# A change to a kernel

A Trainium2 kernel in Tile. Each change is traced through the code before it is run; then its result is given, and at the end why.

## The inputs

From the reference program:

~~~python
D_MODEL = 1024
BATCH = 1
SEQ = 512
DEPTH = 1
DEC_BATCH = 8
DEC_SEQ = 1
PAST_LEN = 2048
PAGE_SIZE = 128
HEAD_DIM = 64
NSA_WIDTH = D_MODEL // 2
NSA_HEADS = NSA_WIDTH // HEAD_DIM
NSA_GROUPS = 2
NSA_REP = NSA_HEADS // NSA_GROUPS
CMP_BLOCK = 32
CMP_STRIDE = 16
CMP_HIDDEN = 128
SEL_BLOCK = 64
SEL_TOPN = 16
WINDOW = 512
FORCE_BONUS = 1.0e4
DIFF_WIDTH = D_MODEL - NSA_WIDTH
DIFF_VDIM = 2 * HEAD_DIM
DIFF_HEADS = DIFF_WIDTH // DIFF_VDIM
MIX_WIDTH = NSA_WIDTH + DIFF_WIDTH
D_FF = ((8 * D_MODEL // 3 + 255) // 256) * 256
CONV_W = 3
ROPE_THETA = 10000.0
Q_BLOCK = 128
RMS_EPS = 1e-6
ATTN_SCALE = 1.0 / math.sqrt(HEAD_DIM)
KV_W = NSA_GROUPS * HEAD_DIM
SPLITS = (NSA_WIDTH, KV_W, KV_W, KV_W, KV_W, KV_W, KV_W, NSA_HEADS * 3,
          DIFF_HEADS * 2 * HEAD_DIM, DIFF_HEADS * 2 * HEAD_DIM, DIFF_WIDTH)
IN_WIDTH = NSA_WIDTH + 6 * KV_W + NSA_HEADS * 3 + 2 * DIFF_HEADS * 2 * HEAD_DIM + DIFF_WIDTH
kernel_name = "nsa_diffattn_parallel_convffn_step"
~~~

The reference program's inputs, by name, type and shape:

~~~text
x_prompt: float32 [1, 512, 1024]
x_sample: float32 [8, 1, 1024]
cache_cmp_k: float32 [1, 160, 128, 2, 64]
cache_cmp_v: float32 [1, 160, 128, 2, 64]
cache_sel_k: float32 [1, 160, 128, 2, 64]
cache_sel_v: float32 [1, 160, 128, 2, 64]
cache_diff_k: float32 [1, 160, 128, 4, 2, 64]
cache_diff_v: float32 [1, 160, 128, 4, 128]
cache_win_k: float32 [1, 8, 512, 2, 64]
cache_win_v: float32 [1, 8, 512, 2, 64]
state_ffn_conv: float32 [1, 8, 2, 5632]
page_table: int32 [8, 16]
attn_norm: float32 [1, 1024]
w_in: float32 [1, 1024, 2840]
cmp_pos_k: float32 [1, 32, 64]
cmp_w1_k: float32 [1, 2048, 128]
cmp_w2_k: float32 [1, 128, 64]
cmp_pos_v: float32 [1, 32, 64]
cmp_w1_v: float32 [1, 2048, 128]
cmp_w2_v: float32 [1, 128, 64]
lambda_q1: float32 [1, 64]
lambda_k1: float32 [1, 64]
lambda_q2: float32 [1, 64]
lambda_k2: float32 [1, 64]
subln_g: float32 [1, 128]
w_out: float32 [1, 1024, 1024]
ffn_norm: float32 [1, 1024]
w_up: float32 [1, 1024, 5632]
conv_w: float32 [1, 3, 5632]
conv_b: float32 [1, 5632]
w_down: float32 [1, 2816, 1024]
final_norm: float32 [1024]
~~~

## The kernel

This version passes the check below. Parts that the changes do not touch are left out, as marked.

~~~python
import numpy as np
import concourse.bacc as bacc
import concourse.bass as bass
import concourse.tile as tile
from concourse import mybir
from concourse.bass_utils import run_bass_kernel_spmd
F32 = mybir.dt.float32
F32R = mybir.dt.float32r
BF16 = mybir.dt.bfloat16
I32 = mybir.dt.int32
AF = mybir.ActivationFunctionType
OP = mybir.AluOpType
AX = mybir.AxisListType
PSUM = bass.MemoryType.PSUM
D = 1024
S = 512
B = 8
NT = S + B
# ... lines 19 to 24 left out
NP = FF // 128
# ... lines 26 to 32 left out
(T_SK, T_SV, T_WK, T_WV) = (10, 11, 12, 13)
# ... lines 34 to 37 left out
OUT_TILES = [T_CK, T_CV, T_SK, T_SV, T_WK, T_WV] + list(T_DK) + list(T_DV)
def _constants():
# ... lines 40 to 73 left out
    for k, a in c.items():
        off[k] = (n, a.shape[1])
        cols.append(a.astype(f))
# ... lines 77 to 93 left out
def _pack(i):
# ... lines 95 to 97 left out
    a["xT"] = x.T.reshape(KT, 128, NT)
# ... lines 99 to 102 left out
    tiles = [None] * T_G
    tiles[T_CK], tiles[T_CV], tiles[T_SK], tiles[T_SV] = ck, cv, sk, sv
    tiles[T_WK], tiles[T_WV] = wk, wv
# ... lines 106 to 108 left out
        tiles[T_Q[r]] = q0[:, :, r].reshape(D, 128)
        tiles[T_DQ[r]] = dq[:, r * 128:(r + 1) * 128]
        tiles[T_DK[r]] = dk[:, r * 128:(r + 1) * 128]
        tiles[T_DV[r]] = dv[:, r * 128:(r + 1) * 128]
    a["w_in"] = np.stack([_ktiles(t) for t in tiles])
    wo = f["w_out"].reshape(D, D)
    wo = np.concatenate([wo[:512].reshape(2, 4, 64, D).transpose(1, 0, 2, 3).reshape(512, D), wo[512:]], 0)
    a["w_out"] = np.stack([_ktiles(wo[:, m * 128:(m + 1) * 128]) for m in range(8)])
    wu = f["w_up"].reshape(D, 2, NP, 128)
    a["w_up"] = np.stack([_ktiles(wu[:, s, j]) for j in range(NP) for s in range(2)])
# ... lines 119 to 125 left out
    for kv in "kv":
        w1 = f["cmp_w1_" + kv].reshape(2, 2, 8, 64, 128)
        a["w1" + kv] = w1.transpose(0, 1, 3, 2, 4).reshape(2, 128, 1024)
        cmp.append(f["cache_cmp_" + kv].reshape(NPOOL, 8, 2, 8, 2, 64)
# ... lines 130 to 158 left out
def _unpack(r):
# ... lines 160 to 163 left out
    P, Q = slice(0, S), slice(S, NT)
# ... lines 165 to 167 left out
    for s, lead, n in ((P, (1, 1, S), S), (Q, (1, B, 1), B)):
        out += [small(t, s).reshape(lead + (2, 64)) for t in range(4)]
        out += [dcat(6, s).reshape(lead + (4, 2, 64)), dcat(10, s).reshape(lead + (4, 128))]
        if s is P:
            out += [small(t, s).reshape(lead + (2, 64)) for t in (4, 5)]
            out.append(pc)
        else:
            out.append(r["swk"].transpose(0, 2, 1).reshape(1, B, WIN, 2, 64))
            out.append(r["swv"].transpose(0, 2, 1, 3).reshape(1, B, WIN, 2, 64))
            out.append(sc)
# ... lines 178 to 189 left out
        self.t, self.eng, self.of = None, None, None
class Slot:
    def __init__(self, ring):
# ... lines 193 to 195 left out
        if n:
            self.needs.append(ring.slots[n - 1].got)
        ring.slots.append(self)
class Ring:
    def __init__(self, size):
        self.size, self.slots = size, []
# ... lines 202 to 206 left out
class Issue:
    AFTER = {"pe": 0.22, "act": 0.06, "dve": 0.08, "pool": 0.1, "dma": 2.0, None: 0.0}
# ... lines 209 to 222 left out
    def spawn(self, gen, prio=5, t=0.0, eng=None):
# ... lines 224 to 232 left out
        self.procs.append(p)
        self.step(p)
    def step(self, p):
        up, self.cur = self.cur, p
        try:
            while True:
# ... lines 239 to 244 left out
                elif isinstance(r, Slot):
                    p["wait"] = list(r.needs)
                elif isinstance(r, float):
# ... lines 248 to 257 left out
    def ready(self, p):
        for e in list(p["wait"]):
# ... lines 260 to 263 left out
            if e.of is not None:
                p["after"].append((e.of, t - e.t))
# ... lines 266 to 274 left out
    def urgency(self, p, o, t):
        if self.plan is None:
            return t + 0.01 * (p["prio"](t) if callable(p["prio"]) else p["prio"])
        return self.plan.get((p["name"], p["k"]), t) + (self.STICK * self.turn(p) if o[0] == "pe" else 0.0)
    def turn(self, p):
        return self.TURN.get(self.last + self.KIND.get(p["gen"].__name__, "r"), 0.0)
    def run(self):
        while self.procs:
            ready = []
            for p in list(self.procs):
# ... lines 285 to 291 left out
                o = min(ops, key=lambda o: self.start(p, o) + o[1]) if isinstance(ops, list) else ops
                ready.append((self.start(p, o), p, o))
# ... lines 294 to 299 left out
            first = min(ready, key=lambda x: x[0])
            t, p, o = min((x for x in ready if x[2][0] == first[2][0] and x[0] <= first[0] + self.IDLE),
                          key=lambda x: (self.urgency(x[1], x[2], x[0]), x[0], x[1]["name"]))
# ... lines 303 to 305 left out
            if o[0] == "pe":
                end += self.turn(p)
# ... lines 308 to 311 left out
            if p["of"] is not None:
                p["after"].append((p["of"], (self.AFTER[p["eng"]] if p["eng"] != o[0] else 0.0) + p["pause"]))
            n = len(self.done)
            self.done.append((p["name"], p["k"], o[0], t, end, p["after"]))
# ... lines 316 to 337 left out
def _build(tc, T, plan, last):
    nc = tc.nc
    te, ve, se, ge, sy = nc.tensor, nc.vector, nc.scalar, nc.gpsimd, nc.sync
# ... lines 341 to 349 left out
        ve.scalar_tensor_tensor(out=out, in0=a, scalar=s, in1=b, op0=o0, op1=o1, **kw)
# ... lines 351 to 373 left out
        acc = 0.0
# ... lines 375 to 382 left out
    ROLE = {"acc": (0, 1, 2, 3), "m": (4, 5), "k": (6, 7), "s": (0, 1, 7, 2), "o": (3,), "v": (6,)}
    turn = dict.fromkeys(ROLE, 0)
    def ps(role):
        b = ROLE[role][turn[role] % len(ROLE[role])]
        turn[role] += 1
# ... lines 388 to 399 left out
    raw, prep = {}, {}
    def load_w(pool, key, src, n=1024):
        raw[key] = pool("wr", [128, 1024], F32, 3)
        sy.dma_start(out=raw[key][:, :n], in_=src)
    def prep_w(key, eng=None, n=1024):
        prep[key] = whl(n)
        split(*prep[key], raw[key][:, :n], eng)
    numbers = {}
    def page(dst, src, i):
# ... lines 409 to 414 left out
        sy.dma_start(out=dst, in_=src[bass.ds(numbers[k][i - k], 1)].rearrange("o p f -> (o p) f"))
    def rms(pool, ssq, n, nt=NT):
# ... lines 417 to 432 left out
        ve.tensor_scalar(out=y.bitcast(I32), in0=v.bitcast(I32), scalar1=-0.5, scalar2=float(0x5f3759df),
                         op0=OP.mult, op1=OP.add)
# ... lines 435 to 440 left out
        for j0 in range(0, nb, 4):
# ... lines 442 to 446 left out
            out.append(q)
# ... lines 448 to 458 left out
    P = Pool(tc, "P", side="right")
    zst = {t: P(f"z{t}", [128, NT]) for t in (T_SK, T_SV, T_WK, T_WV) + T_DK + T_DV}
    Sd = P("Sd", [128, NB + 8])
    Sn = P("Sn", [128, 2])
    fac = P("fac", [128, 16])
    qu = [P(f"qu{r}", [128, NT]) for r in range(4)]
    pch = {kv: P("ph" + kv, [128, 8, 2, 68], F32R) for kv in "kv"}
# ... lines 466 to 480 left out
    ORDER = list(T_DQ) + list(T_Q) + [T_G, T_CK, T_CV, T_SK, T_WK] + list(T_DK) + [T_SV, T_WV] + list(T_DV)
# ... lines 482 to 484 left out
    ge.memset(Qzd, 0.0)
    ge.memset(Qcd, 0.0)
# ... lines 487 to 490 left out
    sy.dma_start(out=nrm, in_=T["norms"])
    xr = {}
    def load_x(k):
        if k % 2 == 0:
            xr[k] = KR("kp", [128, 1040], F32, NK)
            xr[k + 1] = xr[k]
        sy.dma_start(out=xr[k][:, NT * (k % 2):NT * (k % 2) + NT], in_=T["xT"][k])
    t0, t1, t2 = ORDER[:3]
    for t in (t0, t1):
        raw[t] = X("wr", [128, 1024], F32, 3)
        prep[t] = whl(1024)
    halves = [slice(0, 512), slice(512, 1024)]
    load_x(0)
    sy.dma_start(out=raw[t0][:, halves[0]], in_=wsrc(t0)[:, halves[0]])
    load_x(1)
    sy.dma_start(out=raw[t0][:, halves[1]], in_=wsrc(t0)[:, halves[1]])
    for k in range(2, KT):
        load_x(k)
    sy.dma_start(out=raw[t1], in_=wsrc(t1))
    load_w(X, t2, wsrc(t2))
    sy.dma_start(out=ptt, in_=T["pt"])
    sy.dma_start(out=cst, in_=T["cst"])
    sy.dma_start(out=cosT, in_=T["cos"])
    sy.dma_start(out=sinT, in_=T["sin"])
    sy.dma_start(out=cst1, in_=T["cst1"])
    sy.dma_start(out=lamt, in_=T["lam"].to_broadcast([128, 256]))
    sy.dma_start(out=pos.rearrange("p a b c -> p (a b c)"), in_=T["pos"])
    def x_at(k):
        return xr[k][:, NT * (k % 2):NT * (k % 2) + NT]
# ... lines 520 to 522 left out
    def w_parts(t, c):
        h, l = prep[t]
        split(h[:, c], l[:, c], raw[t][:, c])
    tt(ge, rstd, x_at(0), x_at(0), OP.mult)
    for k in range(1, 4):
        sq = X("tmp", [128, NT], F32, 2)
        tt(ge, sq, x_at(k), x_at(k), OP.mult)
        tt(ge, rstd, rstd, sq, OP.add)
# ... lines 531 to 536 left out
    split(*prep[t1], raw[t1])
# ... lines 538 to 544 left out
    Q = Issue(plan)
# ... lines 546 to 550 left out
    def E(*key):
        return ev.setdefault(key, Event())
    def used(ring, n, t=None):
        slots = [ring.slot() for _ in range(n)]
# ... lines 555 to 565 left out
    def f_sub(out, a, b, n):
        return [("dve", tdve(n), lambda: sub(ve, out, a, b)), ("pool", tpool2(n), lambda: sub(ge, out, a, b))]
    def f_copy3(out, in_, n):
        return f_copy(out, in_, n) + [("pool", tcopy(n), lambda: ge.tensor_copy(out=out, in_=in_))]
    def f_copy(out, in_, n):
        return [("act", tact(n), lambda: act(out, in_)), ("dve", tdve2(n), lambda: ve.tensor_copy(out=out, in_=in_))]
    def p_setup():
        def f():
            ve.memset(cm[:, 0:S - 128], 0.0)
            ve.tensor_copy(out=cm[:, S - 128:], in_=cst1[:, 320:448])
            for t in (Qzs, Qzc, Qcn, Qcu):
                ge.memset(t, 0.0)
        yield ("dve", 0.45, f), E("memset")
        def f():
            for j in range(2):
                s = X("lamp", [128, 64])
                stt(s, lamt[:, 128 * j:128 * j + 64], 1.0, lamt[:, 128 * j + 64:128 * j + 128],
                    OP.mult, OP.mult, accum_out=lam[:, j:j + 1])
        yield ("dve", 0.5, f),
        yield ("act", 0.2, lambda: act(lam[:, 2:4], lam[:, 0:2], AF.Exp)),
        def f():
            tt(ve, lam[:, 4:5], lam[:, 2:3], lam[:, 3:4], OP.subtract)
            ve.tensor_scalar(out=lam[:, 5:6], in0=lam[:, 4:5], scalar1=float(0.8 - 0.6), scalar2=-1.0,
                             op0=OP.add, op1=OP.mult)
            stt(lam[:, 6:7], C["dm"][:, 1:2], lam[:, 5:6], C["dm"][:, 0:1], OP.mult, OP.add)
            ts(ve, lam[:, 7:8], nrm[:, 24:25], float(1.0 - (0.8 - 0.6)))
        yield ("dve", 0.7, f), E("lam")
    def p_cos(z, t, e):
        yield ("pool", tpool2(NT), lambda: tt(ge, t, z, cosT, OP.mult)), e
# ... lines 595 to 611 left out
        def f():
            q = box["q"] = X("sq", [128, 2, B], F32, 2)
            for b in range(4):
                ve.tensor_copy(out=q[32 * b:32 * b + 32, 0], in_=zs[32 * (b ^ 1):32 * (b ^ 1) + 32])
            tt(ve, q[:, 1], zs, cosT[:, c], OP.mult)
# ... lines 617 to 620 left out
        def f():
            for m in range(2):
                s = slice(64 * m, 64 * m + 64)
                ts(ve, Qcd[s, h, m:16:2], q[s, 0], SC)
        yield ("dve", 0.36, f), sl.done
        def f():
            for m in range(2):
                ve.tensor_copy(out=Qzd[:, h, m::34], in_=Qcd[:, h, m:16:2])
        yield ("dve", 0.27, f), E("Qzd", h)
    def out_z(t, z):
        sy.dma_start(out=T["zT"][OUT_TILES.index(t)], in_=z)
    def p_after(t, z, zsl):
        done = (zsl.done,) if zsl else ()
        if t in (T_CK, T_CV):
            yield from p_chunks("k" if t == T_CK else "v", z)
            yield (("dma", 0.8, lambda: out_z(t, z)), E("after", t)) + done
        elif t == T_G:
            yield from p_gate(z, done)
        elif t in T_Q:
            r = T_Q.index(t)
            yield E("memset")
            def f():
                for g in range(2):
                    s = slice(64 * g, 64 * g + 64)
                    act(Qcu[s, 4 * g + r::8], z[s, S:NT], scale=SC)
            yield ("act", 0.43, f),
            yield from p_rope(z, qr[r])
            def f():
                for g in range(2):
                    s = slice(64 * g, 64 * g + 64)
                    act(Qcn[s, 4 * g + r::8], qr[r][s, S:NT], scale=SC)
# ... lines 652 to 655 left out
                def f():
                    for dst, src in ((Qzc, Qcu), (Qzs, Qcn)):
                        for b4 in range(4):
                            ve.tensor_copy(out=dst[:, :, b4, 8 * b4:8 * b4 + 8],
                                           in_=src.rearrange("p (a b c) -> p a b c", b=4, c=8)[:, :, b4])
                yield ("dve", 1.5, f), E("Qz")
        elif t in T_DQ:
            yield from p_sample_q(T_DQ.index(t), z)
            yield from p_rope(z, dqr[T_DQ.index(t)], E("after", t), *done)
        elif t in (T_SK, T_WK) or t in T_DK:
# ... lines 666 to 678 left out
        def f():
            p = box["p"] = ps("m")
            for qb in range(4):
                te.transpose(p[:, qb * 24:(qb + 1) * 24], z[0:24, qb * 128:(qb + 1) * 128], ident[0:24, 0:24])
            te.transpose(p[0:8, 96:120], z[0:24, S:NT], ident[0:24, 0:24])
        yield (("pe", 0.55, f), sl) + done
        g8 = X("g8", [8, 24])
        def f():
            act(flat(gN), box["p"][:, 0:96])
            act(g8, box["p"][0:8, 96:120])
# ... lines 689 to 691 left out
        def f():
            p = box["p"] = ps("m")
            for b2 in range(2):
                mm(p[:, 24 * b2:24 * b2 + 24], cst1[0:8, 128 * b2:128 * b2 + 128], g8, True, True)
            mm(p[0:64, 48:72], cst1[0:8, 256:320], g8, True, True)
# ... lines 697 to 707 left out
        def f():
            ve.tensor_reduce(out=gB, in_=gt[:, 0:2].rearrange("p a (b c) -> p a c b", c=3), axis=AX.X, op=OP.add)
            ve.tensor_reduce(out=gC, in_=gt[0:64, 2].rearrange("p (b c) -> p c b", c=3), axis=AX.X, op=OP.add)
        yield ("dve", 0.4, f, PS), E("after", T_G)
    def p_chunks(kv, z):
# ... lines 713 to 723 left out
        def f():
            split(h[:, :, 64:66], l[:, :, 64:66], pos[:, "kv".index(kv)])
            ge.memset(f32(pch[kv][:, :, :, 66:68]), 0.0)
# ... lines 727 to 729 left out
    def p_wraw():
        for n in range(4, len(WSEQ)):
# ... lines 732 to 734 left out
            def f():
                if t == T_G:
                    load_w(X, t, T["w_g"].rearrange("p a b -> p (a b)"), 512)
                else:
                    load_w(X, t, T["w1k"][t[1]] if isinstance(t, tuple) else wsrc(t))
            yield ("dma", 0.8 if t == T_G else 1.5, f), sl, E("raw", n)
    def p_wprep():
        for n in range(4, len(WSEQ)):
            t = WSEQ[n]
            yield E("raw", n)
            if isinstance(t, tuple):
                h, l = (flat(x) for x in w1["k", t[1]])
            else:
# ... lines 748 to 750 left out
                h, l = prep[t] = whl(1024)
            if t == T_G:
                x, y = (a[:, 0:512].rearrange("p (a b) -> p a b", b=64) for a in (raw[t], h))
# ... lines 754 to 756 left out
            yield ("act", tact(1024), lambda: act(h, raw[t])),
            yield f_sub(l, raw[t], f32(h), 1024), E("w", n), wrslot[n].done
    def new_z(t):
        if t in T_Q:
            return qu[T_Q.index(t)], None
        if t in T_DV or t in (T_SV, T_WV):
            return zst[t], None
        return None, ZR.slot()
    def blocks(acc, t, hf, ks):
        wh, wl = prep[t]
# ... lines 767 to 784 left out
        for hf in (1, 0):
# ... lines 786 to 800 left out
                    def f():
                        if k == 0:
                            accs[hf] = ps("acc")
                        blocks(accs[hf], t, hf, [k])
# ... lines 805 to 812 left out
    def p_kload():
        for i in range(NSLOT):
            sl = kslot[i] = KS.slot()
            yield sl
            def f():
                t = KR("kp", [128, 1040], F32, NK)[:, 0:1024].rearrange("p (a b) -> p a b", b=512)
                for n in range(2):
                    page(t[:, n], T["kpg"], 2 * i + n)
                kslots[i] = t
            yield ("dma", 1.48, f), sl, E("kp", i)
# ... lines 823 to 846 left out
        def f():
            KR.close()
            RAW[0] = Pool(tc, "R0", side="right")
# ... lines 850 to 854 left out
    def p_new_scores():
        for t in T_DK + (T_SK,):
# ... lines 857 to 861 left out
        def f():
            p = box["p"] = ps("m")
            for h in range(4):
                mm(p[32 * h:32 * h + 32, 0:8], Qcd[:, h], zst[T_DK[h]][:, S:NT], True, True)
            for b2 in range(2):
                mm(p[0:32, 8 + 8 * b2:16 + 8 * b2], Qcn[:, 32 * b2:32 * b2 + 32], zst[T_SK][:, S:NT], True, True)
# ... lines 868 to 888 left out
        def f():
            ve.tensor_reduce(out=fac[:, 11:12], in_=fac[:, 6:11], axis=AX.X, op=OP.add)
            ve.reciprocal(out=fac[:, 12:13], in_=fac[:, 11:12])
            tt(ve, fac[:, 12:13], fac[:, 12:13], lam[:, 6:7], OP.mult)
# ... lines 893 to 896 left out
    def f_scale(x, s, n):
        return [("dve", tdve2(n), lambda: ts(ve, x, x, s)), ("pool", tpool(n), lambda: ts(ge, x, x, s)),
# ... lines 899 to 903 left out
        for hf in range(2):
            blocks(acc0[t0, hf], t0, hf, [k])
    for hf in range(2):
        blocks(acc0[t1, hf], t1, hf, range(KT))
    prep_w(t2)
# ... lines 909 to 911 left out
    prep_w(ORDER[3])
# ... lines 913 to 930 left out
    Q.free.update(dma=-7.0, act=-1.0, dve=-2.0, pool=-8.0)
# ... lines 932 to 970 left out
    def p_stage2():
# ... lines 972 to 975 left out
        def f():
            sy.dma_start(out=flat(w2), in_=T["w2"])
            sy.dma_start(out=w1v[0], in_=T["w1v"][0])
        yield ("dma", 1.6, f), E("w1vr", 0)
        yield ("dma", 1.5, lambda: sy.dma_start(out=w1v[1], in_=T["w1v"][1])), E("w1vr", 1)
        def f():
            ge.memset(w2p, 0.0)
            ge.memset(vcp, 0.0)
        yield ("pool", 0.6, f),
        def f():
            for g in range(2):
                ts(ve, w2p[:, g, g * 64:(g + 1) * 64], w2[:, 0], 0.5)
            ts(ve, w2v, w2[:, 1], 0.5)
            ve.tensor_scalar(out=flat(madd), in0=C["mcmp"], scalar1=-NEG, scalar2=NEG, op0=OP.mult, op1=OP.add)
# ... lines 990 to 998 left out
    def p_load():
        yield E("R0")
        for b in range(B):
            if b == 1:
                yield E("w1vr", 1)
            for n4 in range(4):
                sl = rwslot[b, n4] = RW[b % 2].slot()
                yield sl
                def f():
                    t = RAW[b % 2]("cp", [128, 4, 384], F32, 4)
                    for j in range(4):
                        page(t[:, j], T["cpg"], 128 + 16 * b + 4 * n4 + j)
                    craw[b, n4] = t
                yield ("dma", 2.5, f), sl, E("pg", b, n4)
    def p_split():
        yield E("w", NIN - 1)
        yield E("pg", 0, 0)
        for n, (b, kv, sh) in enumerate(cunits):
            sl = WH.slot()
            yield sl
            def f():
                chl[n] = whl() + (sl,)
                for a in chl[n][:2]:
                    ge.memset(f32(a[:, 1024:1028]), 0.0)
# ... lines 1023 to 1079 left out
                def f():
                    if (b4, n4) == (0, 0):
                        box["p"] = ps("k")
                    for j in range(4):
                        mm(box["p"][32 * j:32 * j + 32, n4 * 128:(n4 + 1) * 128], Qzs[:, b2, b4],
                           craw[b, n4][:, j, 256:384], b4 == 0 and n4 == 0, b4 == 3 and n4 == 3)
# ... lines 1086 to 1096 left out
        def f():
            box["x"] = Bp("hx", [128, 256], F32, 2)[:, :n]
            box["y"] = Bp("hy", [128, 256], F32, 2)[:, :n]
            act(box["x"], acc[:, :n], AF.Identity, bias=cb[:, v:v + 1])
# ... lines 1101 to 1114 left out
        def f():
            p = box["p"] = ps("m")
            for g in range(2):
                if kv == "k":
                    mm(p[:, 0:128], w2p[:, g], hg[:, g * 128:(g + 1) * 128], g == 0, g == 1)
                else:
                    mm(p[:, g * 64:(g + 1) * 64], hg[:, g * 128:(g + 1) * 128], w2v, True, True)
# ... lines 1122 to 1137 left out
                def f():
                    if i + q == 0:
                        box["p"] = ps("acc")
                    c = slice(i, i + 66)
                    mm(box["p"][:, :132].rearrange("p (a b) -> p a b", b=66), wh[:, q], x[:, q, :, c], i + q == 0, False)
                    mm(box["p"][:, :66], wl[:, q], x[:, q, 0, c], False, i + q == 8)
# ... lines 1144 to 1158 left out
            def f():
                p = box["p"] = ps("m")
                for g in range(2):
                    mm(p[:, 32 * g:32 * g + 32], w2p[:, g], hg[:, 32 * g:32 * g + 32], True, True)
# ... lines 1163 to 1167 left out
        def f():
            p = box["p"] = ps("m")
            mm(p[0:64, 0:64], hg, w2v, True, True)
        yield ("pe", 0.22, f), sl, box["sl"].done
        def f():
            for par in range(2):
                for g in range(2):
                    o = par * 64 + g * 32
                    act(vcp[o:o + 32, par, g], box["p"][g * 32:(g + 1) * 32, 0:64])
        yield ("act", 0.9, f), sl.done, E("vcp")
    def p_cmp(r):
# ... lines 1179 to 1181 left out
        def f():
            p = box["p"] = ps("m")
            for qb in range(4):
                mm(p[:, qb * 64:(qb + 1) * 64], qu[r][:, qb * 128:(qb + 1) * 128], kcp, True, True)
        yield ("pe", 0.9, f), sl, E("qu", r)
        bc = lambda ap: ap.rearrange("p (a b) -> p a b", b=2)[:, :, :, None].to_broadcast([128, 4, 2, 32])
        def f():
            s1 = box["s"] = C1("s1", [128, 4, 2, 32], F32, 1)
            tt(ve, s1, box["p"][:, 0:256].rearrange("p (a b c) -> p a b c", b=2, c=32),
               madd[:, :, None, :].to_broadcast([128, 4, 2, 32]), OP.add)
# ... lines 1192 to 1199 left out
        yield ("pool", tpool2(256), lambda: tt(ge, s1, s1, m01, OP.mult)),
        def f():
            ve.tensor_reduce(out=sm[:, 1], in_=s1.rearrange("p a b c -> p (a b) c"), axis=AX.X, op=OP.add)
            ve.tensor_scalar(out=sm[:, 1], in0=sm[:, 1], scalar1=1e-30, scalar2=None, op0=OP.max)
            ve.reciprocal(out=sm[:, 2], in_=sm[:, 1])
            s2 = sm[:, 2].rearrange("p (a b) -> p a b", b=2)
            tt(ve, s2, s2, gN[:, :, 3 * r:24:12], OP.mult)
        yield ("dve", 1.0, f),
        yield ("pool", tpool2(256), lambda: tt(ge, Pc[:, :, r], s1, bc(sm[:, 2]), OP.mult)), E("Pc", r)
# ... lines 1209 to 1270 left out
            def f():
                p = box["p"] = ps("m")
                for k in range(4):
                    te.transpose(p[:, k * 128:(k + 1) * 128], t[:, k * 128:(k + 1) * 128], ident)
            yield ("pe", 0.46, f), sl
            yield ("act", tact(512), lambda: act(t, box["p"])), sl.done, E("Sd", j)
    def p_vn():
# ... lines 1278 to 1280 left out
        for js in ((0, 1, 2, 3), (4,)):
            sl = MR.slot()
            yield sl
            def g():
                p = box["p"] = ps("m")
                for j in js:
                    te.transpose(p[0:8, (j % 4) * 128:(j % 4) * 128 + 128], zst[((T_WV,) + T_DV)[j]][:, S:NT], ident)
# ... lines 1288 to 1292 left out
        def g():
            ve.tensor_copy(out=svn, in_=zst[T_SV][:, S:NT])
# ... lines 1295 to 1373 left out
    def p_wload():
        for b in range(B):
# ... lines 1376 to 1378 left out
            def f():
                wk[b] = P(f"qu{b % 4}", [128, NT])[:, 0:WIN]
                sy.dma_start(out=wk[b], in_=T["wink"][b])
            yield ("dma", 0.8, f), sl, E("wl", b)
    def p_wstore(b):
        yield ("dma", 0.8, lambda: sy.dma_start(out=T["swk"][b], in_=wk[b])),
        yield E("wm", b)
        yield (None, 0.0, lambda: None), wkslot[b].done
    def p_window():
# ... lines 1388 to 1391 left out
        for b in range(B):
# ... lines 1393 to 1395 left out
            yield ("dve", 0.15, lambda: ve.tensor_copy(out=t[:, WIN - 1:WIN], in_=zst[T_WK][:, S + b:S + b + 1])),
            Q.spawn(p_wstore(b), -1, Q.now, "dve")
            def f():
                if b == 0:
                    box["p"] = ps("k")
                for j in range(4):
                    mm(box["p"][32 * j:32 * j + 32, 128 * b2:128 * b2 + 128], Qzs[:, b2, b4],
                       t[:, j * 128:(j + 1) * 128], b4 == 0, b4 == 3)
# ... lines 1404 to 1406 left out
    PL = {}
    units = [(x, r, (0, 1)) for r in range(4) for x in ("swd" if r < 3 else "dsw")]
    NU = len(units)
    V, pcs = {}, []
# ... lines 1411 to 1413 left out
        box = {}
        def f():
            p = box["p"] = ps("m")
            for k in range(4):
                te.transpose(p[:, k * 128:(k + 1) * 128], z[:, k * 128:(k + 1) * 128], ident)
        yield ("pe", 0.46, f), sl
        t = out()
        yield (f_out(t, lambda: box["p"], 512), sl.done) + sets
    def f_out(t, p, n):
        return [("act", tact(n), lambda: act(t, p())), ("dve", tdve(n), lambda: ve.tensor_copy(out=t, in_=p()), PS)]
    def p_values():
        for n4 in range(4):
            yield E("spl", len(cunits) - 1, n4)
        sl = WH.slot()
        yield sl
        sl.got.t = -50.0
        for (br, t), v in zip((("s", T_SV), ("w", T_WV)), whl(512)):
            V[br] = f32(v)
            yield from p_natural(zst[t], lambda: V[br], E("V", br))
    def p_pc():
        yield E("right")
        for r in range(4):
            yield E("Pc", r)
        for rp in range(2):
            sl = MR.slot()
            yield sl
            box = {}
            def f():
                p = box["p"] = ps("m")
                for qb in range(4):
                    te.transpose(p[:, qb * 128:(qb + 1) * 128],
                                 Pc[:, qb, 2 * rp:2 * rp + 2].rearrange("p a b c -> p (a b c)"), ident)
            yield ("pe", 0.46, f), sl
            yield (f_out(pcs[0][:, rp], lambda: box["p"], 512), sl.done) + ((E("pc"),) if rp else ())
    def p_switch():
        for n4 in range(4):
            yield E("spl", len(cunits) - 1, n4)
            yield E("scored", B - 1, n4)
        yield E("prod", len(cunits) - 3)
        def f():
            RAW[1].close()
            RAW[0].close()
# ... lines 1456 to 1462 stand in the diff
            yield E("Pc", r)
        yield E("prod", len(cunits) - 1)
        yield E("w2", "k", B - 1)
        def f():
            C1.close()
            PL["AT"] = Pool(tc, "AT")
        yield (None, 0.0, f), E("left")
    def p_outs():
        for t in OUT_TILES[2:]:
            yield E("after", t)
            yield ("dma", 0.8, lambda: out_z(t, zst[t])),
            yield 1.2
        yield (None, 0.0, lambda: None), E("outs")
# ... lines 1476 to 1482 stand in the diff
    wslots, vslots = {}, {}
    def v_load(i):
        t = PL["VR"]("vp", [128, 2, 640], F32, NV)
        for n in range(2):
            page(t[:, n], T["vpg"], 128 + 2 * i + n)
        vslots[i] = t
    PACKS = (0, 1), (2,), (3,)
    tpair = lambda n: n * 0.00172 + 0.02
    def p_qk(i):
        br, r, gs = units[i]
        wslot = wslots[i] = WR.slot()
        x, k = (dqr[r], zst[T_DK[r]]) if br == "d" else (qr[r], zst[T_SK if br == "s" else T_WK])
        for qs in PACKS:
            slots = [SR.slot() for _ in gs]
            yield slots[0]
            for e in slots[1].needs[:-1]:
                yield e
            box = {}
            def f():
                p = box["p"] = [ps("s") for _ in gs]
                o = 0
                for q in qs:
                    n = 128 * (q + 1)
                    for g in gs:
                        s = slice(64 * g, 64 * g + 64)
                        mm(p[g][:, o:o + n], x[s, n - 128:n], k[s, :n], True, True)
                    o += n
            yield (("pe", tpair(sum(128 * (q + 1) for q in qs)), f),) + tuple(slots)
            for g in gs:
                Q.spawn(p_exp(i, g, qs, box, slots[g], wslot), 2, Q.now, "pe")
    def p_exp(i, g, qs, box, sl, wslot):
        first = qs[0] == 0 and g == 0
        yield wslot if first else wslot.got
        xs, o = {}, 0
        for q in qs:
            n = 128 * (q + 1)
            x = xs[q] = box["p"][g][:, o:o + n]
            o += n
            def f():
                if q == 0 and g == 0:
                    W[i] = at("w", [128, 6, 4], F32, 4)
                ve.tensor_tensor_reduce(out=x, in0=x, in1=cm[:, S - n:], scale=-SC, scalar=3e38, op0=OP.add, op1=OP.min,
                                        accum_out=W[i][:, g, q:q + 1])
            yield (("dve", tdve(n), f, PS),) + ((wslot,) if first and q == 0 else ())
        for q in qs:
# ... lines 1528 to 1530 left out
            def f():
                t = at(f"p{q}", [128, n], F32, NPR[q])
                act(t, xs[q], AF.Exp, bias=W[i][:, g, q:q + 1], scale=-1.0, accum_out=W[i][:, 2 + g, q:q + 1])
                PB[i, g, q] = t, pr
            yield (("act", tact(n) + 0.28, f), pr, E("exp", i, g, q)) + ((sl.done,) if q == qs[-1] else ())
    def p_scale(i):
        br, r, gs = units[i]
        for g in gs:
            for q in range(4):
                yield E("exp", i, g, q)
            w = W[i]
            def f():
# ... lines 1543 to 1546 left out
                elif g:
# ... lines 1548 to 1575 left out
                def f():
                    p = box["p"] = ps("m")
                    for j, (k, q) in enumerate(ch):
                        te.transpose(p[:, j * 128:(j + 1) * 128], PB[i, g, q][0][:, k * 128:(k + 1) * 128], ident)
# ... lines 1580 to 1585 left out
        def f(eng):
            box["t"] = at("pt", [128, 512], F32, 6)
            if eng is se:
                act(box["t"][:, :n], box["p"][:, :n])
            else:
                eng.tensor_copy(out=box["t"][:, :n], in_=box["p"][:, :n])
# ... lines 1592 to 1597 left out
    def p_pv(i):
# ... lines 1599 to 1606 left out
        else:
            yield E("V", br)
# ... lines 1609 to 1611 left out
        for k in range(4):
# ... lines 1613 to 1616 left out
            def f():
                if first and k == 0:
                    o[0] = ps("o")
                    if br == "s":
                        for g in gs:
                            mm(o[0][half[g]], vcp[:, r % 2, g], pcs[0][:, r // 2], True, False)
                v = V["d", r] if br == "d" else V[br]
# ... lines 1624 to 1629 left out
            if k == 3:
                sets.append(E("pv", i))
            yield (("pe", tpair(n) + (tpair(512) if br == "s" and k == 0 else 0), f),) + tuple(sets)
    def p_dv(i):
# ... lines 1634 to 1637 left out
        def out():
            V["d", r] = at("dv", [128, 512], F32, 2)
            return V["d", r]
# ... lines 1641 to 1643 left out
        sl.done.t, sl.done.eng, sl.done.of = E("pv", i).t, "pe", E("pv", i).of
    oh, ol, low = {}, {}, {}
    def p_finish(i):
        br, r, gs = units[i]
        yield E("pv", i)
        yield E("outs")
        if br == "w":
            o, osl = O["s", r]
            def f():
                if r % 2 == 0:
                    low[r // 2] = P(f"ph{'kv'[r // 2]}", [128, 2, 544], F32R)
                oh[r] = A(f"q{r}", [128, NT], F32R)
                ol[r] = low[r // 2][:, r % 2, :NT]
                act(oh[r][:, :S], o)
# ... lines 1658 to 1664 left out
        def f():
            box["t"], box["q"] = at("t1", [128, S]), at("sq1", [128, S])
            act(box["q"], o, AF.Square)
# ... lines 1668 to 1670 left out
        def f():
            oh[4 + r] = A(f"dq{r}", [128, NT], F32R)
            ol[4 + r] = P(f"z{T_DK[r]}", [128, NT], F32R)
            stt(box["t"], box["t"], lam[:, 7:8], box["r"][0], OP.mult, OP.mult)
# ... lines 1675 to 1689 left out
    def p_vload():
        yield E("right")
        for i in range(64):
            sl = VS.slot()
            yield sl
            yield ("dma", 1.95, lambda: v_load(i)), sl, E("vs", i)
# ... lines 1696 to 1698 left out
    def p_win():
        yield E("kcT", 1)
        yield E("vn")
        for b in range(B):
            if b > 1:
                yield E("vb", b - 2)
            yield ("dma", 0.75, lambda: sy.dma_start(out=win(b), in_=T["winv"][b])),
            yield 5.0
            yield ("dma", 0.05, lambda: sy.dma_start(out=win(b)[127:128, 3], in_=vn[b:b + 1, 0])), E("win", b)
            yield 4.0
            yield ("dma", 0.75, lambda: sy.dma_start(out=T["swv"][b], in_=win(b))),
# ... lines 1710 to 1722 left out
            def f():
                nonlocal vb
                if x == 0:
                    vb = ps("v")
                mm(vb[0:32, 256 * x + 128:256 * x + 256], PTc[:, 32 * b2:32 * b2 + 32], vc[:, b], True, False)
# ... lines 1728 to 1735 left out
                    def f():
                        for j in range(2):
                            n = n4 + 4 * (2 * y + j)
                            for h in range(4):
                                mm(d[32 * h:32 * h + 32], Sd[:, n * 128 + 32 * h:n * 128 + 32 * h + 32],
                                   pg[:, j, h * 128:(h + 1) * 128], n4 == 0 and y == 0 and j == 0 and h > 0, False)
                    yield ("pe", 0.45, f),
                def f():
                    for j in range(4):
                        mm(s[32 * j:32 * j + 32], Ss[:, b2, 128 * n4 + 32 * j:128 * n4 + 32 * j + 32],
                           vslots[8 * b + 2 * n4 + j // 2][:, j % 2, 512:640], False, False)
                    vprog[0] += 1
                yield ("pe", 0.23, f), ev["vslot", 8 * b + 2 * n4].done, ev["vslot", 8 * b + 2 * n4 + 1].done
            def f():
                for j in range(4):
                    mm(s[32 * j:32 * j + 32], Sw[:, b2, 32 * j:32 * j + 32], wv[:, j], False, True)
# ... lines 1752 to 1760 left out
        def f():
            p = box["p"] = ps("m")
            mm(p[:, 0:32], od, C["cd"], True, True)
        yield ("pe", 0.1, f), sl
        def f():
            act(o2[:, 0], box["p"][:, 0:32])
            act(o2[:, 1], box["p"][:, 0:32], AF.Square)
# ... lines 1768 to 1780 left out
        def f():
            ez = box["ez"] = at("ez", [128, 2, 2, 64])
            for x in range(2):
                tt(ve, ez[:, x], v[:, x, 1].rearrange("p (g c) -> p g c", g=2),
                   C["mk8"][:, 2 * b4 + 2 * x:2 * b4 + 2 * x + 2, None].to_broadcast([128, 2, 64]), OP.mult)
                stt(od, v[:, x, 0], C["db"][:, b + x:b + x + 1], od, OP.mult, OP.add)
# ... lines 1787 to 1789 left out
        def f():
            p = box["p"] = ps("m")
            for x in range(2):
                mm(p[:, 4 * x:4 * x + 4], flat(box["ez"][:, x]), C["r4"], True, True)
        yield ("pe", 0.1, f), m
        def f():
            o = osm.rearrange("p (a b) -> p a b", b=8)[:, :, b:b + 2]
            tt(ve, o, o, box["p"][:, 0:8].rearrange("p (a b) -> p b a", b=4), OP.add)
        yield ("dve", 0.18, f, PS), m.done, E("half", b // 2)
    def wo(m):
        return T["w_out"][m].rearrange("p k m -> p (k m)")
    KORD = [4, 0, 5, 1, 6, 2, 7, 3]
    def out_part(acc, m, hf, ks):
        c = slice(hf * HC, (hf + 1) * HC)
        wh, wl = prep["o", m]
        for k in ks:
            s = slice(k * 128, (k + 1) * 128)
            mm(acc[:, :HC], wh[:, s], oh[k][:, c], k == KORD[0], False)
            mm(acc[:, :HC], wh[:, s], ol[k][:, c], False, False)
            mm(acc[:, :HC], wl[:, s], oh[k][:, c], False, k == KORD[-1])
    def p_wo_first():
        for e in [E("outs"), E("vn")]:
            yield e
        for m in range(2):
            for x in range(2):
                yield E("dv", 2 * m + x)
                def f():
                    raw["o", m, x] = P(f"z{T_DV[2 * m + x]}", [128, NT])[:, 0:512]
                    sy.dma_start(out=raw["o", m, x], in_=wo(m)[:, 512 * x:512 * x + 512])
                yield ("dma", 0.75, f), E("wor", m, x)
        yield E("vs", 63)
        for m in range(2):
            slots = [VS.slot() for _ in range(2)]
            for sl in slots:
                yield sl
                sl.got.t = -50.0
            h, l = prep["o", m] = [PL["VR"]("vp", [128, 2, 640], F32R, NV).rearrange("p a b -> p (a b)")[:, 0:1024]
                                   for _ in range(2)]
            for x in range(2):
                yield E("wor", m, x)
                c = slice(512 * x, 512 * x + 512)
                yield ("act", tact(512), lambda: act(h[:, c], raw["o", m, x])),
                yield (f_sub(l[:, c], raw["o", m, x], f32(h[:, c]), 512),) + ((E("wo", m),) if x else ())
    def p_wo():
        yield E("V", "w")
        sl = WH.slot()
        yield sl
        sl.got.t = -50.0
# ... lines 1838 to 1851 stand in the diff
        yield sl
        for k in KORD:
            yield E("o", k)
            if hf:
                yield E("os", k)
            def f():
                if k == KORD[0]:
                    oacc[m, hf] = ps(role)
                out_part(oacc[m, hf], m, hf, [k])
            yield (("pe", 3 * tpe(HC), f),) + ((sl,) if k == KORD[0] else ())
    def p_main():
        for e in (E("left"), E("Sw"), E("Ss", 1)):
            yield e
        yield cacc["v", B - 1].done
        for i in range(NU):
            yield from p_qk(i)
            aprog[0] += 1.0
        for hf, m in ((0, 1), (1, 0), (1, 1), (0, 2)):
            Q.spawn(p_out(m, hf, SR, "s"), 7, Q.now)
        Q.spawn(p_out(2, 1, OR, "o"), 7, Q.now)
    def p_seq(f, idx):
        def all_of():
            for i in idx:
                yield from f(i)
        g = all_of()
        g.__name__ = f.__name__
        return g
    w1slot = [RW[1].slot() for _ in range(2)]
    for sl in w1slot:
        sl.got.t = -50.0
    for f, prio in ((p_stage2(), 0), (p_load(), 0), (p_w1v(), 0), (p_split(), 1), (p_product(), 3), (p_group("k"), 2), (p_group("v"), 2), (p_scores(), 2), (p_wload(), -1), (p_window(), 1),
                    (p_turned(), 5), (p_vn(), 5), (p_nsa(0), 1), (p_nsa(1), 1), (p_cmp_sample(0), 1),
                    (p_cmp_sample(1), 1), (p_switch(), 0), (p_outs(), -3),
                    (p_vload(), 0), (p_win(), -1), (p_main(), 3),
                    (p_values(), 2), (p_pc(), 2), (p_seq(p_scale, range(NU)), 1),
                    (p_seq(p_turn, range(NU)), 1), (p_seq(p_pv, range(NU)), 0),
# ... lines 1888 to 1894 stand in the diff
    if not last:
        raise Planned(max(d[4] for d in Q.done), Q.latest())
    W0, VR = PL["W0"], PL["VR"]
    PL["AT"].close()
    Bp.close()
    F = Pool(tc, "F")
    ssq2 = F("ssq2", [128, NT])
    rst2 = F("rst2", [128, NT])
    ssy = F("ssy", [128, NT])
    cvw = F("cvw", [128, NP, 2, 4])
    stt_ = F("stt", [128, NP, 2, B, 2])
    sco = F("sco", [128, NP, 2, B, 2])
    pco = F("pco", [128, NP, 2, 2])
    FX = Pool(tc, "FX")
    gh = FX("gh", [128, KT, NT], F32R)
    gl = FX("gl", [128, KT, NT], F32R)
    x2d = nc.dram_tensor("x2", [KT, 128, NT], F32, kind="Internal").ap()
    def wu(t):
        return T["w_up"][t].rearrange("p k m -> p (k m)")
    def wload(key, src, n=1024):
# ... lines 1915 to 1921 stand in the diff
        def finish_m(m):
            x = xs[m]
            act(gh[:, m], x, scale=nrm[:, 8 + m:9 + m])
            stt(gl[:, m], x, nrm[:, 8 + m:9 + m], f32(gh[:, m]), OP.mult, OP.subtract)
            pend.append(sumsq(ssq2, x, m, x2d[m]))
# ... lines 1927 to 1959 stand in the diff
        else:
            q = F("sqf", [128, NT], F32, 1)
            tt(ge, q, x, x, OP.mult)
            tt(ge, ss, q, ss, OP.add)
        yield
        if store is not None:
# ... lines 1966 to 1971 stand in the diff
    A.close()
    H = Pool(tc, "H", side="right")
    hh = H("hh", [128, NP, NT], F32R)
    hl = H("hl", [128, NP, NT], F32R)
    UW = S + 2 + 3 * B
    CW = UW - 2
    pieces = [(m, a, min(a + 8, NP)) for m in range(8) for a in range(0, NP, 8)]
    def wd(i):
        if i < len(pieces):
            m, a, b = pieces[i]
            wload(("d", m, a), T["w_down"][m][:, a:b].rearrange("p k m -> p (k m)"), (b - a) * 128)
    def pd(i, eng):
        if i < len(pieces):
            m, a, b = pieces[i]
            prep_w(("d", m, a), eng, (b - a) * 128)
    def up():
        n = 2 * NP
        us, late = {}, []
        def evac(u, us_, acc, hf):
            if hf == 0:
                tt(ve, u[:, 2:2 + HC], acc[:, :HC], rst2[:, :HC], OP.mult)
            else:
                tt(ve, u[:, 2 + HC:2 + S], acc[:, :S - HC], rst2[:, HC:S], OP.mult)
                tt(ve, us_[:, :, 2], acc[:, S - HC:HC], rst2[:, S:], OP.mult)
        for t in range(n):
            j, ab = divmod(t, 2)
            if t + 3 < n:
# ... lines 1999 to 2007 stand in the diff
            ge.memset(u[:, 0:2], 0.0)
            us_ = u[:, S + 2:].rearrange("p (b c) -> p b c", c=3)
            ge.tensor_copy(out=us_[:, :, 0:2], in_=stt_[:, j, ab])
            us[t] = u
            for hf in range(2):
                c = slice(hf * HC, (hf + 1) * HC)
                acc = ps("acc")
                for k in range(KT):
                    s = slice(k * 128, (k + 1) * 128)
                    mm(acc[:, :HC], wh[:, s], gh[:, k, c], k == 0, False)
                    mm(acc[:, :HC], wh[:, s], gl[:, k, c], False, False)
                    mm(acc[:, :HC], wl[:, s], gh[:, k, c], False, k == KT - 1)
                yield True
                late.append((u, us_, acc, hf))
# ... lines 2022 to 2036 stand in the diff
            else:
                pend.append(conv(j, ab, u, us_, us))
        pd(1, ge)
    def conv(j, ab, u, us_, us):
        w = cvw[:, j, ab]
        c = H("c", [128, CW], F32, 3)
        act(c, u[:, 2:UW], AF.Identity, bias=w[:, 3:4], scale=w[:, 2:3])
        ge.tensor_copy(out=pco[:, j, ab], in_=u[:, S:S + 2])
        ge.tensor_copy(out=sco[:, j, ab], in_=us_[:, :, 1:3])
        stt(c, u[:, 1:UW - 1], w[:, 1:2], c, OP.mult, OP.add)
        stt(c, u[:, 0:UW - 2], w[:, 0:1], c, OP.mult, OP.add)
        yield
        if ab == 0:
            act(c, c, AF.Silu)
            us["a", j] = c
            return
        a = us["a", j]
        h = H("h", [128, NT], F32, 2)
        tt(ve, h[:, :S], a[:, :S], c[:, :S], OP.mult)
        samp = lambda x: x[:, S + 2:CW:3]
        tt(ve, h[:, S:], samp(a), samp(c), OP.mult)
        split(hh[:, j], hl[:, j], h, ve)
        yield
    drive(up())
    drain_pend()
    sy.dma_start(out=T["pconv"], in_=pco.rearrange("p a b c -> p (a b c)"))
    sy.dma_start(out=T["sconv"], in_=sco.rearrange("p a b c d -> p (a b c d)"))
    FX.close()
    FY = Pool(tc, "FY")
    y = FY("y", [128, KT, NT])
    last = [FY(f"d{x}", [128, (NP - 16) * 128], F32R) for x in "hl"]
    HL = 264
    def down():
        for m in range(8):
            sy.dma_start(out=y[:, m], in_=x2d[m])
            accs = [ps("acc") for _ in range(2)]
            cols = [slice(0, HC), slice(HC, NT)] if m < 7 else [slice(0, HL), slice(HL, NT)]
            def part(hf, i, ks=None):
                _, a, b = pieces[i]
                c = cols[hf]
                o = accs[hf][:, :c.stop - c.start]
                wh, wl = prep["d", m, a]
# ... lines 2079 to 2086 left out
            if m < 7:
                for i in range(3 * m, 3 * m + 3):
                    wd(i + 3)
                    if i:
                        pd(i + 1, ge if i % 3 == 0 else ve)
# ... lines 2092 to 2096 left out
                pend.append(sumsq(ssy, y[:, m], m))
                continue
            pd(22, ve)
            prep["d", 7, 16] = last
            split(*last, raw["d", 7, 16][:, :(NP - 16) * 128])
            for hf in range(2):
# ... lines 2103 to 2107 left out
                pend.append(finish(hf))
    def finish(hf):
        c = slice(HL, NT) if hf else slice(0, HL)
        n = c.stop - c.start
        sq = F("sqf", [128, NT], F32, 1)[:, :n]
# ... lines 2113 to 2115 left out
        g = rms(F, [ssy[:, c], sq], D, n)
# ... lines 2117 to 2120 left out
        for m in range(8):
# ... lines 2122 to 2125 left out
            if m % 2:
                sy.dma_start(out=T["yT"][m - 1:m + 1, :, c].rearrange("k p n -> p k n"), in_=y[:, m - 1:m + 1, c])
# ... lines 2128 to 2130 left out
    for pl in (FY, F, H, G, PSP):
        pl.close()
REHEARSALS = 8
def kernel(**inputs):
    arrays = _pack(inputs)
    plan, tried = None, []
    for k in range(REHEARSALS + 1):
        nc = bacc.Bacc("TRN2", target_bir_lowering=False, num_devices=1)
        T = {}
# ... lines 2140 to 2146 left out
        except Planned as p:
            tried.append((p.end, k, plan))
# ... lines 2149 to 2151 left out
~~~

## The check

Each version is built for the chip and then run in the instruction-level simulator with its race detector on. The run must end, and the outputs must be finite and agree with the reference within bounds. A version can fail by a data race, a semaphore race, a deadlock, NaN or inf, wrong values, a read of memory that it has not written, or a refusal by the build. The simulator fills memory that was never written with NaN and refuses most reads of bytes that still belong to an earlier tile. Tile gives a tile its slot at its first write; tiles of one tag take their slots in the order in which the code first writes them, while other ready work may be reordered; a deadlock over slots is found when the kernel is built.

## Change 1, to the kernel above

~~~diff
--- before.py
+++ after.py
@@ -1456,7 +1456,7 @@
             Q0.close()
             PL["W0"] = Pool(tc, "W0", side="right")
             PL["VR"] = Pool(tc, "VR", side="right")
-            pcs.append(PL["W0"]("wo", [128, 1024], F32, 2).rearrange("p (a b) -> p a b", b=512))
+            pcs.append(PL["W0"]("wo", [128, 1024], F32, 3).rearrange("p (a b) -> p a b", b=512))
         yield (None, 0.0, f), E("right")
         yield E("vcp")
         for r in range(4):
@@ -1476,7 +1476,7 @@
     def at(*args):
         return PL["AT"](*args)
     PTR, DV, WR, TMP = Ring(6), Ring(2), Ring(4), Ring(1)
-    NPR = (5, 5, 5, 5)
+    NPR = (5, 5, 5, 4)
     PR = [Ring(n) for n in NPR]
     VS = Ring(NV)
     PB, PT, W, O = {}, {}, {}, {}
@@ -1838,14 +1838,24 @@
         for m, i in ((2, units.index(("s", 2, (0, 1)))), (3, NU - 1)):
             yield E("pv", i)
             def f():
-                raw["o", m] = PL["W0"]("wo", [128, 1024], F32, 2)
-                sy.dma_start(out=raw["o", m], in_=wo(m))
-            yield ("dma", 1.5, f),
+                for j in (m,) if m == 2 else (m, m + 1):
+                    raw["o", j] = PL["W0"]("wo", [128, 1024], F32, 3)
+                    sy.dma_start(out=raw["o", j], in_=wo(j))
+            yield ("dma", 1.5 if m == 2 else 3.0, f),
             yield 2.0
             h, l = prep["o", m] = whl(1024)
             yield ("act", tact(1024), lambda: act(h, raw["o", m])),
             yield f_sub(l, raw["o", m], f32(h), 1024), E("wo", m)
-    oacc = {}
+    oacc, xs = {}, {}
+    def p_residual():
+        yield E("outs")
+        for m, t, e in ((0, T_SV, E("V", "w")), (1, T_WV, E("V", "w")), (2, T_SK, E("exp", NU - 2, 1, 3)),
+                        (3, T_WK, E("exp", NU - 1, 1, 3))):
+            yield e
+            def f():
+                xs[m] = P(f"z{t}", [128, NT])
+                sy.dma_start(out=xs[m], in_=T["xT"][m])
+            yield ("dma", 0.8, f),
     def p_out(m, hf, ring, role):
         yield E("wo", m)
         sl = ring.slot()
@@ -1888,7 +1898,7 @@
                     (p_seq(p_dv, [i for i in range(NU) if units[i][0] == "d"]), 3),
                     (p_seq(p_finish, [i for i in range(NU) if units[i][0] != "s"]), 1), (p_v(), v_prio),
                     (p_wo_first(), 4),
-                    (p_wo(), 4),
+                    (p_wo(), 4), (p_residual(), 4),
                     (p_out(0, 0, VB, "v"), 7)):
         Q.spawn(f, prio)
     Q.run()
@@ -1915,7 +1925,7 @@
         if key not in raw:
             load_w(F, key, src, n)
     def wout():
-        xs, acc = {}, oacc
+        acc = oacc
         def evac(m, hf):
             c = slice(hf * HC, (hf + 1) * HC)
             tt(ve, xs[m][:, c], acc.pop((m, hf))[:, :HC], xs[m][:, c], OP.add)
@@ -1927,33 +1937,30 @@
         def begin(m):
             xs[m] = F("xr", [128, NT], F32, 3)
             sy.dma_start(out=xs[m], in_=T["xT"][m])
-        def ahead(m):
-            for k in range(max(4, m + 1), m + 4):
-                if k < 8:
-                    wload(("o", k), wo(k))
-                elif k < 11:
-                    wload(("u", k - 8), wu(k - 8))
-            key = ("o", m + 1) if m < 7 else ("u", 0)
-            if key not in prep:
-                prep_w(key, ge if m % 2 else ve)
+        def weights(k):
+            return (("o", k), wo(k)) if k < 8 else (("u", k - 8), wu(k - 8))
         ROLE["acc"], turn["acc"] = (1, 0, 2, 3), 0
-        begin(0)
-        begin(1)
+        for k in range(5, 8):
+            wload(*weights(k))
+        for m in range(4, 7):
+            begin(m)
         sy.dma_start(out=cvw.rearrange("p a b c -> p (a b c)"), in_=T["conv"])
         sy.dma_start(out=stt_.rearrange("p a b c d -> p (a b c d)"), in_=T["state"])
         for m in range(8):
-            if m > 1:
-                begin(m)
             for hf in range(2):
                 if (m, hf) not in acc:
                     acc[m, hf] = ps("acc")
                     out_part(acc[m, hf], m, hf, KORD)
                 if m > 1:
                     yield True
-                if hf == 0:
-                    ahead(m)
                 evac(m, hf)
             finish_m(m)
+            if m > 1:
+                if m == 5:
+                    begin(7)
+                prep_w(weights(m + 2)[0], ve)
+                if 2 < m < 7:
+                    wload(*weights(m + 5))
     def sumsq(ss, x, m, store=None):
         if m == 0:
             tt(ge, ss, x, x, OP.mult)
@@ -1966,6 +1973,7 @@
             sy.dma_start(out=store, in_=x)
     drive(wout())
     drain_pend()
+    ROLE["acc"], turn["acc"] = (0, 1, 2, 3, 6, 7), 4
     VR.close()
     W0.close()
     P.close()
@@ -1999,9 +2007,9 @@
                 wload(("u", t + 3), wu(t + 3))
             else:
                 wd(t + 3 - n)
-            if t + 1 < n:
-                prep_w(("u", t + 1), ge)
-            else:
+            if 0 < t < n - 1:
+                prep_w(("u", t + 1), ve)
+            elif t:
                 pd(0, ve)
             wh, wl = prep["u", t]
             u = H("u", [128, UW], F32, 3)
@@ -2022,15 +2030,15 @@
                 if (t, hf) == (0, 1):
                     g = rms(F, ssq2, D)
                     next(g)
-                elif (t, hf) == (1, 0):
+                elif (t, hf) == (1, 1):
                     q = next(g)
                     act(rst2[:, :S], q[0][:, :S])
                     act(rst2[:, S:], q[1][:, :B])
-                if (t, hf) >= (1, 0):
+                if (t, hf) >= (1, 1):
                     for x in late:
                         evac(*x)
                     late.clear()
-                    if t == 1 and hf == 0:
+                    if t == 1:
                         pend.append(conv(0, 0, us[0], us_0, us))
             if t == 0:
                 us_0 = us_
~~~

### Trace

1. Hunks in order.
- `pcs.append(PL["W0"]("wo", ..., 3)`: tag `wo` goes from 2 to 3 buffers of 4096 B.
- `NPR = (5, 5, 5, 4)`: tag `p3`, [128,512] F32, loses 2048 B; `PR[3]` becomes `Ring(4)`.
- `p_wo`: the second trip also loads `raw["o", 4]`. `xs` moves out of `wout`. A new `p_residual` loads xT rows 0-3 into P tags `z{T_SV}`, `z{T_WV}`, `z{T_SK}`, `z{T_WK}`.
- Spawn list: adds `p_residual()`.
- `wout`: new schedule of weight loads (`wr`), preparation (`whl`) and residual loads (`xr`, 3 buffers).
- After `wout`: `ROLE["acc"]` becomes (0,1,2,3,6,7) with turn 4.
- `up`: preparation moves to VectorE and is skipped at t=0; the first evacuation moves from (1,0) to (1,1).

2. Tag `wo`. First writes come in the order pcs, o2, o3, o4, so o4 may take the slot of pcs. Is pcs still to be read then? Units are s0 w0 d0 s1 w1 d1 s2 w2 d2 d3 s3 w3. pcs is read by `p_pv` of the s units, the last being unit 10. The o3/o4 trip waits for `E("pv", 11)`, and `p_seq(p_pv, range(NU))` has emitted unit 10 by then. Closed. `for j in (m,) if m == 2 else (m, m + 1)` parses as one conditional tuple, giving 2, then 3 and 4.

3. Space. W0 grows by 4096 B and AT shrinks by 2048 B. Other pool sizes are not printed, so no total can be formed. W0 opens in `p_switch`, while C1 may still be open; AT opens only after C1 closes, so the AT saving does not help that earlier moment. This remains a risk without a number.

4. `PR[3]` with 4 slots. Each unit makes two q=3 tiles, g=0 and g=1. `p_scale` needs both g of one unit, hence two slots; four hold two whole units. Slot order is chained by `self.needs.append(ring.slots[n - 1].got)`, and the tile call uses the same `NPR[q]`. Turning goes in unit order, so the oldest two can always be released. No cycle.

5. `p_residual`: who still reads the old z tiles? It is enough for a new tile of a one-buffer tag that every access to the old one is emitted first.
- All four are stored by `p_outs`; `yield E("outs")` covers that.
- T_SV and T_WV: `p_values` transposes s, then w; `E("V", "w")` follows both.
- T_SK: read by `p_qk` of s units, last unit 10. `E("exp", 10, 1, 3)` comes after the last pack's matmuls, which emit both g together. T_WK likewise with unit 11.
- `p_new_scores` and `p_window` read T_SK and T_WK columns S on; `p_main` waits for `E("Sw")` and `E("Ss", 1)` before unit 0. The bodies between are left out, but `E("Sw")` names the result of `p_window`'s scores; `E("Ss", 1)` is that of `p_scores`, not of `p_new_scores`.
- `p_vn` reads `zst[T_WV]` and `zst[T_SV][:, S:NT]`. `p_wo_first` waits for `E("vn")`; `p_residual` does not. Is this reversible in time? `p_vn`'s own first waits are left out. `p_values` starts only after `E("spl", len(cunits) - 1, n4)`, the split of the last compression page unit of batch 7. The reads of `p_vn` need new-token z tiles from the projection stage, far earlier in issue time. No printed line forces the order; the schedule strongly favours it. A residual risk.

6. Names: `xs` in `p_exp` is a local. `p_residual`'s `f` binds m and t and runs when its op is chosen, before the generator moves on. `evac` reads `xs[m]` for m=0..3 from P and m=4..7 from F. `P.close()` follows `drain_pend()`, so the x2d stores from P tiles are emitted before it.

7. `wr` by hand (3 buffers). Before the loop o5, o6, o7 take slots 0, 1, 2. m=2 prepares o4 from W0 and loads nothing. m=3: prepare o5, load u0 in slot 0. m=4: prepare o6, load u1 in slot 1. m=5: prepare o7, load u2 in slot 2. m=6: prepare u0, load u3 in slot 0. m=7: prepare u1. In `up`, t=0: u3 is in `raw`, skipped. t=1: u4 takes slot 1, u1 being already prepared; prepare u2. t=2: u5 in slot 2, then prepare u3. At t the load of u(t+3) takes the slot of u(t), prepared at t-1. At t=43: `wd(2)`, then `elif t: pd(0, ve)`. Closed.

8. `whl`. The buffer count is left out; two pairs must suffice. After `finish_m(m)`, weight m has no matmul left, so live pairs are m+1 and the new m+2. m=2: o3 and o4. m=6: o7 and u0. m=7: u0 and u1. At t=0 nothing is prepared, which is needed because u0 and u1 are both live. At t=1 u2 replaces u0, whose matmuls were emitted at t=0. The old code also held two pairs at once. Closed.

9. `xr`. begin(4), (5), (6) fill three buffers; begin(7) after `finish_m(5)` reuses row 4's. Is the x2d store of row 4 emitted? `sumsq` has one yield, so its store comes at its second step. Row 4's generator joins `pend` after m=4; m=5 gives two `yield True`. `drive` is left out. If it steps one generator per yield with no carry, m=2 ends s0, m=3 s1, m=4 s2, m=5 s3, and s4 would be late. That variant fails against `up`: a pair of `conv` takes 2+3 steps against 4 yields, and the backlog over 22 pairs would outgrow the 3 `u` buffers. With all stepped at each yield, or with carry on exhaustion, s4 is stored by the second yield of m=5. Closed on that count.

10. Banks. In `wout`, acc starts (1,0,2,3) as before; (3,0) takes bank 1 after the preset accumulators of m=0..2 are evacuated. In `up`, turn 4 gives 6, 7 at t=0 and 0, 1 at t=1. Bank 6 held `vb` and then (0,0), evacuated at m=0; bank 7 is a score bank whose last tile is evacuated in `wout`. Four accumulators now wait for rst2. Could `rms` need one of them? Its PSUM role is left out. At the start, four acc banks are live around the first norm, which points to `m` (4,5), and those stay outside the new tuple. Six banks hold four pending. Evacuation is on VectorE, which the Trainium skill's PSUM page allows to read PSUM, one PSUM input per instruction: `acc` with SBUF `rst2`.

11. The delay to (1,1). Order: `next(g)`, write rst2, four evacuations, append `conv(0,0)`, then after the loop append `conv(0,1)`. `us["a", 0]` is set in the second step of the first, ahead of its use by the second. `u` at t=3 reuses u0: `conv(0,0)`'s first step, which holds all its reads of u, falls at t=2's first yield. Closed.

12. Engines: `prep_w(..., ve)` moves an SBUF subtraction from GpSimd to VectorE, legal. The new DMAs are plain F32 DRAM to SBUF on the sync queue; Tile supplies the semaphores.

13. Weighing: no certain fault is found. Risks in order: W0's extra 4 KiB on the right side, then the absent `E("vn")`, then `rms`'s bank. The riskiest new access is the load into `z{T_SK}`/`z{T_WK}`; `E("exp", NU - 2, 1, 3)` and `E("exp", NU - 1, 1, 3)` close it. The forecast is a pass.

Verdict before the run: it passes the check (chance of passing: 77 in 100).

### Result

The version passed the check. It also gave the right result on a Trainium2 chip.

## Why change 1 passed

A near version deadlocked:

~~~text
DeadlockException: Deadlock detected!
Tile xr_7881 (needed by I-7882, InstDMACopy from kernel.py::1940) is waiting for a slot of tag 'xr' (without tag= or offset=, a tile's tag is its name) of pool 'F' (bufs=3); all of that tag's slots are held by xr_7729, xr_7751, xr_7815.
If the tiles on a line above must be live at the same time, raise bufs= for their tag or give some of them another tag.
  line 2152, in kernel: with tile.TileContext(nc) as tc:
~~~

From that version to this one:

~~~diff
--- before.py
+++ after.py
@@ -1936,7 +1936,6 @@
             pend.append(sumsq(ssq2, x, m, x2d[m]))
         def begin(m):
-            if m < 8 and m not in xs:
-                xs[m] = F("xr", [128, NT], F32, 3)
-                sy.dma_start(out=xs[m], in_=T["xT"][m])
+            xs[m] = F("xr", [128, NT], F32, 3)
+            sy.dma_start(out=xs[m], in_=T["xT"][m])
         def weights(k):
             return (("o", k), wo(k)) if k < 8 else (("u", k - 8), wu(k - 8))
@@ -1944,5 +1943,6 @@
         for k in range(5, 8):
             wload(*weights(k))
-        begin(4)
+        for m in range(4, 7):
+            begin(m)
         sy.dma_start(out=cvw.rearrange("p a b c -> p (a b c)"), in_=T["conv"])
         sy.dma_start(out=stt_.rearrange("p a b c d -> p (a b c d)"), in_=T["state"])
@@ -1957,5 +1957,6 @@
             finish_m(m)
             if m > 1:
-                begin(m + 3)
+                if m == 5:
+                    begin(7)
                 prep_w(weights(m + 2)[0], ve)
                 if 2 < m < 7:
~~~

The tightest place is tag `xr`: three buffers serve rows 4 to 7, because rows 0 to 3 now come from P tags. Row 7 must take row 4's slot, so row 4's store, which is on the same sync queue as row 7's load, has to be written in the code before that load.

Row 4's last access is its store to `x2d[4]`. `finish_m(4)` writes `gh` and `gl` from row 4 but only appends the `sumsq` generator, and the store stands after that generator's `yield`. `if m == 5:` before `begin(7)` keeps this right: the two `yield True` of trip 5 come between and let the pending generator run.

The near version loaded row 4 up front and called `begin(m + 3)` straight after `finish_m(m)`. Trips 2 and 3 took rows 5 and 6, and trip 4 asked for row 7 with no yield since row 4's `sumsq` was queued. The message fits: xr_7881 waits while xr_7729, xr_7751 and xr_7815, likely rows 4, 5 and 6, hold all three slots.

The message supplies the slot limit; the code supplies the position of the store.

The trace in hindsight. The forecast was right. Step 9 decided it: it asked whether row 4's store is emitted before `begin(7)` and counted the two yields of trip 5. 

The pass settles the doubts left open: W0's 4 KiB fits, `p_residual` without `E("vn")` builds and runs correctly in this schedule, and the six-bank `acc` role does not collide with `rms`.

Step 9 rested on the unseen `drive`, step 8 on an unseen `whl` buffer count, step 5 on `p_vn`'s unseen waits and step 10 on a guess at `rms`'s PSUM role. Step 13 ranked W0's extra 4 KiB first and called the loads into `z{T_SK}`/`z{T_WK}` the riskiest new access; the near version's deadlock lay in `xr`, which only step 9 treated.

To carry over. When a change moves a tile's prefetch in a loop with deferred generators, count the tag's buffers and check that the reused tile's last deferred access has already been stepped when the new tile is first written. An append to the pending list is not an emitted access.
